# A change to a kernel

A Trainium2 kernel in raw Bass. Each change is traced through the code before it is run; then its result is given, and at the end why.

## The inputs

From the reference program:

~~~python
D_MODEL = 1024
BATCH = 1
SEQ = 256
DEPTH = 1
RET_HEADS = 8
RET_DK = 64
RET_DV = 128
RET_CHUNK = 128
ROPE_BASE = 10000.0
SB_HEADS = 8
SB_DH = 64
SB_BLOCK = 128
PEER_HEADS = 8
N_KEYS = 128
N_EXPERTS = N_KEYS * N_KEYS
PEER_TOPK = 16
PEER_DKEY = 256
PEER_CHUNK = 128
EPS = 1e-6
RET_QK = RET_HEADS * RET_DK
RET_V = RET_HEADS * RET_DV
SB_W = SB_HEADS * SB_DH
IN_SIZES = (RET_QK, RET_QK, RET_V, RET_V, SB_W, SB_W, SB_W, D_MODEL, D_MODEL)
IN_WIDTH = sum(IN_SIZES)
DEPTH_2 = 2
CHUNK = 64
N_MIXERS = 2
N_A_LAYERS = (DEPTH_2 + 1) // 2
N_B_LAYERS = DEPTH_2 // 2
SGU_CHUNK = 2 * CHUNK
SGU_HALF = D_MODEL
SGU_GROUPS = 16
SGU_GROUP_DIM = SGU_HALF // SGU_GROUPS
RWKV_HEAD_DIM = 64
RWKV_HEADS = D_MODEL // RWKV_HEAD_DIM
DECAY_LORA = 64
AAA_LORA = 64
GATE_LORA = 160
GN_EPS = 64e-5
N_SHIFT_MIX = 6
FFN_DIM = 2816
CONV_WIDTH = 3
RMS_EPS = 1e-6
_drawn_inputs = setup_inputs
def setup_inputs(seed=0):
    out = dict(first_inputs(seed))
    for name, value in second_inputs(seed + 1).items():
        if name != "x":
            out[name + "_2"] = value
    return out
def setup_inputs(seed=0):
    import zlib
    import numpy as np
    out = dict(_drawn_inputs(seed))
    spreads = {}
    factors = {'ret_k_norm': 2.995,
     'ret_group_norm': 2.78,
     'sb_q_norm': 3.978,
     'sb_k_norm': 4.257,
     'sgu_b_in_2': 3.666,
     'sgu_g_v_2': 5.213,
     'rwkv_w1_2': 8.0,
     'rwkv_w2_2': 8.0,
     'rwkv_a0_2': 3.331,
     'rwkv_a1_2': 8.0,
     'rwkv_a2_2': 8.0,
     'rwkv_k_k_2': 3.266,
     'rwkv_ln_w_2': 3.01,
     'rwkv_ln_b_2': 7.784,
     'ffn_conv_b_2': 3.216}
    for name, (base, spread) in spreads.items():
        noise = np.random.default_rng([zlib.crc32(name.encode()), seed]).standard_normal(out[name].shape)
        drawn = base * np.exp(spread * noise) if base else spread * noise
        out[name] = __import__('jax').numpy.asarray(drawn.astype(out[name].dtype))
    for name, factor in factors.items():
        out[name] = (out[name] * factor).astype(out[name].dtype)
    return out
~~~

## The kernel

This version passes the check below. Parts that the changes do not touch are left out, as marked.

~~~python
import numpy as np
import concourse.bass as bass
from concourse import mybir
P = 128
D = 1024
KT = D // P
SEQ = 256
TC = SEQ // P
HEADS = 8
DK = 64
DV = 128
N_KEYS = 128
# ... lines 13 to 16 left out
RCH = 64
NRC = SEQ // RCH
PAIRS = 8
# ... lines 20 to 34 left out
CONST_AT = {}
# ... lines 36 to 39 left out
CONST_W = _at
# ... lines 41 to 72 left out
class BankPlan:
# ... lines 74 to 79 left out
    def hold(self, names):
        self.held = {self.at[n][0] for n in names}
# ... lines 82 to 90 left out
class Steps:
    def __init__(self, eng, sem):
        self.eng, self.sem, self.n = eng, sem, 0
    def mark(self, ins):
        ins.then_inc(self.sem, 1)
        self.n += 1
    def sync(self):
        self.eng.wait_ge(self.sem, self.n)
# ... lines 99 to 101 left out
def build(nc, d_x, d_const, d_param, d_rows, d_ring, d_k12, d_u, d_v, d_up, d_down, d_brow, d_final, d_out, upto=99):
    plan = BankPlan()
    sems = {}
    def S(name):
        if name not in sems:
            sems[name] = nc.alloc_semaphore(name)
        return sems[name]
    base = (nc.sbuf_base + 31) // 32 * 32
    total = (nc.sbuf_base + nc.sbuf_bytes_remaining - base) // 4
    def view(name, at, shape, dt=F32):
        return nc.alloc_sbuf_tensor_at(name, [P] + list(shape), dt, offset=base + 4 * at)
# ... lines 113 to 129 left out
    XT_AT = at - KT * SEQ
# ... lines 131 to 133 left out
    EXTRA_AT = at
# ... lines 135 to 142 left out
    ARENA_AT = RING_AT + (RAW_SLOTS + HI_SLOTS) * UNIT_W
    BROW_W = 3072
    BROW_AT = total - BROW_W
# ... lines 146 to 150 left out
    def col(name, j, n=1):
        a = PARAM_AT[name] + j
        return param[:, a:a + n]
    warm = stat[:, 497:504]
# ... lines 155 to 222 left out
    MASKS_AT = CONST_AT["up_to"][0]
    onehot1 = view("onehot1", ROWS_AT, [4, N_KEYS])
    onehot2 = view("onehot2", ROWS_AT + 4 * N_KEYS, [4, N_KEYS])
    assert ROWS_AT + 2 * 4 * N_KEYS <= CONST_W
    GROUPS = SEQ // 4
    assert GROUPS == HALF_TILES and HALF_ROUND == PICK_ROUND + 2 == EXP_ROUND + 3
    a_hi = [view(f"a_hi{i}", XT_AT + SEQ * i, [SEQ], F32R) for i in range(2)]
    a_hi_f = [t[:, :].bitcast(F32) for t in a_hi]
    a_lo = [view(f"a_lo{i}", XT_AT + 512 + SEQ * i, [SEQ], F32R) for i in range(2)]
    b_v = view("b_v", BROW_AT, [D])
    b_s = view("b_s", BROW_AT + 1024, [8, P])
    ln_w = view("ln_w", BROW_AT + 2048, [PAIRS, DK])
    ln_b = view("ln_b", BROW_AT + 2560, [PAIRS, DK])
# ... lines 236 to 251 left out
    assert first_slots == [[2, 3], [0, 1]]
# ... lines 253 to 273 left out
    rT, kT, kkT = (r_k_a[:, i, :, :] for i in range(3))
    sgT, aaT, gT = unit("sgT", 9), unit("aaT", 6), unit("gT", 7)
    vst = unit("vst", 8, (NRC, PAIRS, DK))
    bonusT = unit("bonusT", 0)
    vtok = XN
    ssT, kfT, rateT = unit("ssT", 8), kT, bonusT
# ... lines 280 to 282 left out
    incT = view("incT", XT_AT, [KT, SEQ])
# ... lines 284 to 287 left out
    by_head = lambda name, at_, n=1: view(name, at_, [PAIRS, DK] if n == 1 else [PAIRS, n, DK])
    MX_AT, SG_AT = ARENA_AT + 2048, ARENA_AT + 2048 * 9
    pair_at = [HI_AT + 4096, HI_AT, MX_AT, XN_AT]
    token_at = [raw_at[4], HI_AT + 2048, MX_AT + 2048, XN_AT + 2048]
    rb_x = [by_head(f"rb_x{c}", w, 2) for c, w in enumerate(pair_at)]
    rk_ak = [by_head(f"rk_ak{c}", w + 1024, 2) for c, w in enumerate(pair_at)]
    m_inv, btok, ktok = ([by_head(f"{n}{c}", w + 512 * i) for c, w in enumerate(token_at)] for i, n in enumerate(("m_inv", "btok", "ktok")))
    lane_at = [[raw_at[0] + 512 * i for i in range(4)] + [SG_AT, SG_AT + 512], [raw_at[1] + 512 * i for i in range(6)],
               [raw_at[1] + 3072 + 512 * i for i in range(6)]]
    last_hi = view("last_hi", MX_AT, [UNIT_W], F32R)
    m_ex, m_y, m_x2, m_y2, m_x4, m_y4 = ([by_head(f"{n}{e}", w[i]) for e, w in enumerate(lane_at)] for i, n in enumerate(("m_ex", "m_y", "m_x2", "m_y2", "m_x4", "m_y4")))
    st = [by_head("st0", EXTRA_AT), by_head("st1", SG_AT + 1024)]
    rhs8 = by_head("rhs8", EXTRA_AT + 512)
    u8 = by_head("u8", EXTRA_AT + 1024)
# ... lines 302 to 304 left out
    assert COMPACT_AT + 3 * P <= MASKS_AT
    ident_c = view("ident_c", CONST_AT["iota"][0], [DK])
    compact = [(iu_su[:, 0, :], "iu"), (iu_su[:, 1, :], "su"), (iu_su16[:, 0, :], "iu"), (iu_su16[:, 1, :], "su16"),
               (eu_c[:, :], "eu"), (sl16_c[:, :], "sl16"), (ident_c[:, :], "ident")]
    ys = const[:, DECAY_AT:DECAY_AT + 2048].rearrange("p (c m v) -> p c m v", c=NRC, m=PAIRS)
# ... lines 310 to 315 stand in the diff
        return slice(DK * par, DK * par + DK)
    def of_chunk(t, c):
        return lambda r, p: t[r, p, c * RCH:(c + 1) * RCH]
# ... lines 319 to 336 left out
    def wait_filled(eng, name):
        b, _, fills = plan.at[name]
        eng.wait_ge(filled[b], fills)
        return PS[b]
    def wait_drained(eng, name):
        b, k, _ = plan.at[name]
        eng.wait_ge(drained[b], k + 1)
    def drain(name, ins):
        ins.then_inc(drained[plan.at[name][0]], 1)
# ... lines 346 to 377 left out
    def bc(ap, shape):
        return ap.to_broadcast([P] + list(shape))
    with nc.Block() as block:
        @block.tensor
        def _(pe):
            mm = nc.tensor.matmul
            def fill(name, fills=1):
                b, k, _ = plan.take(name, fills)
# ... lines 386 to 388 left out
            def full(name, ins):
                ins.then_inc(filled[plan.at[name][0]], 1)
            def release_when_filled(n, name):
                b, _, fills = plan.at[name]
# ... lines 393 to 400 left out
            def transposes_of_tokens(i, c):
                banks = [2 * c, 2 * c + 1] if i in split_by_token else range(4)
                for b in banks:
                    fills = 1 if i in split_by_token else 2
                    o = PS[plan.at[("xt", i, b)][0]] if c and fills == 2 else fill(("xt", i, b), fills)
# ... lines 406 to 660 left out
            def hidden(t, q, first, wide=False):
                o = PS[q % 4]
                if first and q < 4:
                    pe.wait_ge(drained[q], plan.uses[q])
# ... lines 665 to 698 left out
            for b in (6, 7):
                pe.wait_ge(drained[b], plan.uses[b])
# ... lines 701 to 787 left out
            def feed_forward(l):
# ... lines 789 to 792 left out
                for b in set(range(8)) - turned:
                    pe.wait_ge(drained[b], plan.uses[b])
# ... lines 795 to 860 left out
            plan.next = 0
            transposes_of_norm(4)
            plan.hold([("xt", 4, b) for b in range(4)])
# ... lines 864 to 893 left out
            for b in range(4):
                if b == 0:
                    hi_arrived("R")(KT - 1)
                    lo_arrived("R")(KT - 1)
# ... lines 898 to 908 stand in the diff
            pe.wait_ge(S("mix_ready"), KT * (MIX.index("G") + 1))
            o = fill(("lg",))
# ... lines 911 to 933 left out
            def add_products(o, lhs, rhs, ps=range(PAIRS), width=DK, first=True, last=True, closed=True):
# ... lines 935 to 948 left out
            a_of, r_of, b_of, k_of, n_of = (lambda c, t=t: of_chunk(t, c) for t in (kkT, rT, aaT, kfT, bonusT))
# ... lines 950 to 952 left out
            v_of = lambda c: lambda r, p: vst[r, c, p, :]
# ... lines 954 to 1013 left out
            def step_add(c):
# ... lines 1015 to 1018 left out
                full_by_heads(("ds", c), add_products(o, bt_of(c), by_pair(u8), closed=False, first=False))
            def step_out(c):
                o = fill(("y_", c), 2)
                add_products(o, r_of(c), by_pair(st[c % 2]), closed=False, last=False)
                add_products(o, rk_of(c), v_of(c), closed=False, first=False, last=False)
                made(c, "u")
                full_by_heads(("y_", c), add_products(o, rb_of(c), by_pair(u8), closed=False, first=False))
# ... lines 1026 to 1031 stand in the diff
            for c in first:
                squares(c, c)
            for c in first:
# ... lines 1035 to 1053 left out
            c = NRC - 1
# ... lines 1055 to 1081 left out
            def turned(th):
                pe.wait_ge(S("ys_ready"), 2 * th + 2)
# ... lines 1084 to 1117 left out
            for th in range(2):
                turned(th)
                plan.next = 2 * th
# ... lines 1121 to 1127 left out
        def _(sp):
# ... lines 1129 to 1166 left out
            if upto >= 4:
# ... lines 1168 to 1177 left out
                for n in range(RAW_SLOTS):
                    if upto >= 5 and n == 0:
                        sp.wait_ge(S("gates_applied"), GROUPS)
                        sp.dma_start(const[:, MASKS_AT:], d_const[:, MASKS_AT:]).then_inc(S("masks_loaded"), 16)
# ... lines 1182 to 1185 left out
            if upto >= 5:
# ... lines 1187 to 1189 left out
                sp.dma_start(ln_w[:, :, :], d_brow[:, 1024:1536].rearrange("p (m v) -> p m v", m=8)).then_inc(S("ln_loaded"), 16)
                sp.dma_start(ln_b[:, :, :], d_brow[:, 1536:2048].rearrange("p (m v) -> p m v", m=8)).then_inc(S("ln_loaded"), 16)
# ... lines 1192 to 1224 left out
            if upto >= 7:
# ... lines 1226 to 1230 left out
                    elif n == UNIT_AT["LORA1"] + 4:
                        sp.wait_ge(S("down_done"), FBLOCKS)
                    load(n, free=n < UNIT_AT["LORA1"] + RAW_SLOTS)
# ... lines 1234 to 1240 stand in the diff
                        sp.dma_start(vst[RCH * par:RCH * par + RCH, c, :, :], src).then_inc(S("vst_loaded"), 16)
                wait_filled(sp, ("tt", NRC - 2))
                for n in range(UNIT_AT["WO"], N_UNITS - 1):
                    load(n)
                wait_filled(sp, ("y_", 0))
                load(N_UNITS - 1)
                wait_filled(sp, ("y_", NRC - 1))
# ... lines 1248 to 1265 left out
        def _(act):
            A = nc.scalar.activation
            step = Steps(act, S("act_steps"))
            def norm_sums(i, before_last=None):
                if i in (0, 2, 3, 4, 6):
                    act.wait_ge(S("warm_ready"), 1)
                    A(warm[:, i:i + 1], warm[:, i:i + 1], ACT.Sqrt)
                order = norm_order(i)
                for n, (c, j) in enumerate(order):
# ... lines 1275 to 1278 left out
                    A(XN[:, c, w], X[:, c, w], ACT.Square, scale=1.0 / 32, accum_out=norm_ss(i, c, j)).then_inc(S("norm_ss"), 1)
# ... lines 1280 to 1283 left out
            def hi_of(name, dst, gain=None):
                o = wait_filled(act, name)
                for m in range(2):
                    scale = 1.0 if gain is None else col(gain[0], gain[1] + m)
                    t = A(dst[:, m, :], o[:, m * SEQ:(m + 1) * SEQ], ACT.Copy, scale=scale)
                t.then_inc(S("turned_hi"), 1)
                hi_made[name] = len(hi_made) + 1
            def norm_split(i, gain, banks=range(4)):
                hi = xu_hi if i in (1, 3, 5) else x_hi
                for b in banks:
                    o = wait_filled(act, ("xt", i, b))
                    for k, w, part in turned_parts(i, b, o):
                        t = A(hi[:, k, w], part, ACT.Copy, scale=col(gain, k))
                    t.then_inc(S("x_hi_ready"), 1)
            made = [0]
            def units_ahead(last):
                while made[0] <= last:
# ... lines 1301 to 1308 left out
                    A(hi_tile(h)[:, :], unit_raw[SLOT_OF[n]][:, :], ACT.Copy).then_inc(S("unit_hi_ready"), 1)
            def copy(name, dst):
                o = wait_filled(act, name)
                drain(name, A(dst, o[:, :], ACT.Copy))
# ... lines 1313 to 1316 left out
            A(unit_hi[0][:, 0:1024], unit_raw[0][:, 0:1024], ACT.Copy).then_inc(S("first_half_hi_ready"), 1)
            wait_loaded(act, 0)
            A(unit_hi[0][:, 1024:], unit_raw[0][:, 1024:], ACT.Copy).then_inc(S("unit_hi_ready"), 1)
# ... lines 1320 to 1324 left out
            def gated(j):
                for c in range(TC):
                    o = wait_filled(act, ("proj", j, c))
                    drain(("proj", j, c), A(proj[:, c, j * 512:(j + 1) * 512], o[:, :], ACT.Silu if j < 9 else ACT.Sigmoid))
            def rows_squared(p):
                for n in range(2):
# ... lines 1331 to 1333 left out
                    for c in range(TC):
                        at_ = 400 + 2 * h + c
                        A(ret_junk[:, 2 * n + c, :], o[:, c * DV:(c + 1) * DV], ACT.Square, accum_out=stat[:, at_:at_ + 1]).then_inc(S("ret_squared"), 1)
                act.wait_ge(S("ret_squared"), 4 * p + 4)
                w = slice(416 + 4 * p, 420 + 4 * p)
                A(stat[:, w], stat[:, 400 + 4 * p:404 + 4 * p], ACT.Sqrt, scale=1.0 / DV, bias=eps).then_inc(S("ret_sd"), 1)
            def retention_hi(b):
                hi_of(("rt", b), ret_hi[:, 2 * b:2 * b + 2, :], ("ret_group_norm", 2 * b))
            for j in range(N_WIN):
# ... lines 1343 to 1348 left out
                if upto >= 2 and j in (0, 1, 4, 5):
# ... lines 1350 to 1352 left out
                    for c in range(TC):
                        o = wait_filled(act, ("proj", j, c))
                        A(tmp[:, 0, c * 512:(c + 1) * 512], o[:, :], ACT.Square).then_inc(S("qk_squared"), 1)
# ... lines 1356 to 1371 left out
                if upto >= 2 and j in (0, 1, 4, 5):
                    act.wait_ge(S("qk_ms"), s + 1)
                    A(stat[:, 128 + 16 * s:144 + 16 * s], stat[:, 64 + 16 * s:80 + 16 * s], ACT.Sqrt, scale=1.0 / DK, bias=eps).then_inc(S("qk_sd"), 1)
# ... lines 1375 to 1414 left out
            def hidden_lo_part(t, q):
                act.wait_ge(S("hidden_filled"), t + 1)
                A(hidden_lo[:, :], PS[q % 4][:, 0:SEQ], ACT.Copy).then_inc(S("hidden_lo_ready"), 1)
# ... lines 1418 to 1422 left out
            def hidden_round(i, first=False):
                for q in range(ROWS_RING):
# ... lines 1425 to 1429 left out
                    A(rows_hi[q % 2][:, :], rows_raw[q][:, :], ACT.Copy).then_inc(S("u_hi_ready"), 1)
# ... lines 1431 to 1440 left out
            def half_round(i, first=False):
                for q in range(ROWS_RING):
# ... lines 1443 to 1448 left out
                    A(rows_hi[q % 2][:, :], rows_raw[q][:, :], ACT.Copy).then_inc(S("u_hi_ready"), 1)
# ... lines 1450 to 1461 left out
            def output_round(i, first=False):
                for q in range(ROWS_RING):
# ... lines 1464 to 1467 left out
                    A(rows_hi[q % 2][:, :], rows_raw[q][:, :], ACT.Copy).then_inc(S("v_hi_ready"), 1)
# ... lines 1469 to 1471 left out
                    A(a_hi[q % 2][:, :], table[:, t, :], ACT.Copy).then_inc(S("a_hi_ready"), 1)
# ... lines 1473 to 1488 left out
            for j in range(2):
                units_ahead(UNIT_AT["SV"] + 4 + 2 * j)
                for c in range(TC):
                    wait_drained(act, ("sv", j, c))
                    step.mark(A(vv[:, c, j * 512:(j + 1) * 512], vv[:, c, j * 512:(j + 1) * 512], ACT.Gelu))
            step.sync()
            for c in range(TC):
                A(sq_junk[:, c, :], vv[:, c, :], ACT.Square, accum_out=stat[:, 432 + c:433 + c]).then_inc(S("vv_ss"), 1)
# ... lines 1497 to 1499 left out
            for b in range(4):
                o = wait_filled(act, ("su", b))
                for m in range(2):
                    t = A(uT[:, 2 * b + m, :], o[:, m * SEQ:(m + 1) * SEQ], ACT.Gelu, bias=col("b_u", 2 * b + m))
                drain(("su", b), t)
            units_ahead(UNIT_AT["SOUT"])
            for b in range(4):
# ... lines 1507 to 1509 left out
                A(y_hi[:, 2 * b:2 * b + 2, :], PS[plan.at[("sp", b)][0]][:, :], ACT.Copy).then_inc(S("y_hi_ready"), 1)
# ... lines 1511 to 1514 left out
            def feed_forward(l):
# ... lines 1516 to 1518 left out
                def hi_up(n, s, turn, half=None):
                    for v in range(2) if half is None else (half,):
                        act.wait_ge(S(f"up{s}{v}_loaded"), turn + (before[s] + 16))
                        A(whole(up_hi[s][v]), whole(up_raw[l][s][v]), ACT.Copy).then_inc(S(f"up_hi{v}_ready"), 1)
                def hi_down(n, s, turn):
                    act.wait_ge(S(f"down{s}_loaded"), turn + (before[s] + 16))
                    A(whole(down_hi[s]), whole(down_raw[s]), ACT.Copy).then_inc(S("down_hi_ready"), 1)
                def block_(n, s, first):
                    if not first:
                        act.wait_ge(S("h_raw_ready"), n + (base_ - 1))
                    for j in range(4):
                        act.wait_ge(S("up_filled"), n * 4 + (4 * base_ + j + 1))
                        A(acc[:, s, j, :], PS[j][:, 0:SEQ], ACT.Copy).then_inc(S("tap2_ready"), 1)
                        act.wait_ge(S("z_added"), n * 4 + (4 * base_ + j + 1))
                        tap = lambda k: param[:, bass.ds(n * 16 + (at_ + 4 * j + k), 1)]
                        A(acc[:, s, j, :], PS[j][:, SEQ:], ACT.Identity, scale=tap(2), bias=tap(3)).then_inc(S("tap2_ready"), 1)
# ... lines 1535 to 1537 left out
                    A(whole(h_hi[s]), whole(h_raw[s]), ACT.Copy).then_inc(S("h_hi_ready"), 1)
# ... lines 1539 to 1569 left out
            for b in range(4):
                o = wait_filled(act, ("xt", 4, b))
                A(XT[:, 2 * b:2 * b + 2, :], o[:, :].rearrange("p (m t) -> p m t", m=2), ACT.Copy).then_inc(S("xt_copied"), 1)
            def mix_hi_of(name):
                _, x, _ = mixes[MIX.index(name)]
                for k in range(KT):
                    act.wait_ge(S("mix_ready"), KT * MIX.index(name) + k + 1)
                    A(splits[name][0][:, k, :], x[:, k, :], ACT.Copy, scale=col("norm_mix1", k)).then_inc(S("mx_hi_ready"), 1)
            mix_hi_of("K")
            units_ahead(UNIT_AT["K"] + 1)
            o = wait_filled(act, ("lora1",))
# ... lines 1581 to 1586 stand in the diff
                copy(("k", b), kT[:, 2 * b:2 * b + 2, :])
                for name, dst, bias in (("w2", sgT, "w0"), ("a2", aaT, "a0")):
                    o = wait_filled(act, (name, b))
                    for m in range(2):
                        t = A(dst[:, 2 * b + m, :], o[:, m * SEQ:(m + 1) * SEQ], ACT.Sigmoid, bias=col(bias, 2 * b + m))
# ... lines 1592 to 1602 stand in the diff
            mix_hi_of("V")
            units_ahead(UNIT_AT["R"] + 3)
            copy(("r", 1), rT[:, 2:4, :])
            wait_loaded(act, UNIT_AT["GATE1"])
            g1 = unit_raw[SLOT_OF[UNIT_AT["GATE1"]]]
            for k in range(KT):
                w = g1[:, k * 160:(k + 1) * 160]
                t = A(w, w, ACT.Copy, scale=col("norm_mix1", k))
            t.then_inc(S("gate1_scaled"), 1)
            act.wait_ge(S("mix_ready"), len(mixes) * KT)
            for b in range(4):
                wait_drained(act, ("a2", b))
            act.wait_ge(S("one_less_ka_ready"), 1)
# ... lines 1616 to 1623 stand in the diff
            units_ahead(UNIT_AT["V"] + 1)
            copy(("r", 3), rT[:, 6:8, :])
            units_ahead(UNIT_AT["V"] + 2)
            o = wait_filled(act, ("lg",))
            A(lora[:, 2, :], o[:, 0:SEQ], ACT.Sigmoid)
            act.wait_ge(S("lora_zeroed"), 1)
            drain(("lg",), A(lora[0:32, 3, :], o[0:32, SEQ:2 * SEQ], ACT.Sigmoid))
            units_ahead(UNIT_AT["V"] + 3)
            act.wait_ge(S("cl_ready"), 1)
            A(incT[:, :, :], clT[:, :, :], ACT.Exp, scale=-DECAY_SCALE).then_inc(S("exp_ready"), 1)
            act.wait_ge(S("cl_before_ready"), 1)
            A(sgT[:, :, :], sgT[:, :, :], ACT.Exp, scale=DECAY_SCALE).then_inc(S("exp_ready"), 1)
            A(decT[:, :, :], clT[:, :, :], ACT.Exp, scale=DECAY_SCALE).then_inc(S("exp_ready"), 1)
# ... lines 1637 to 1640 left out
            for m in range(KT):
                t = A(bonusT[:, m, :], bonusT[:, m, :], ACT.Copy, scale=col("r_k", m))
# ... lines 1643 to 1652 left out
            def out_rows(c):
                copy(("y_", c), ys[:, c, :, :])
# ... lines 1655 to 1667 left out
            def bonus_sums(c):
                o = wait_filled(act, ("bo", c))
                drain(("bo", c), A(bonus[:, c, :], o[:, 0:PAIRS], ACT.Copy))
# ... lines 1671 to 1679 left out
            last = range(NRC - 1, NRC)
# ... lines 1681 to 1688 left out
            def rows_deviation(c):
                act.wait_ge(S("ys_ms"), c + 1)
                at_ = 128 + PAIRS * c
                A(stat[:, at_:at_ + PAIRS], stat[:, at_:at_ + PAIRS], ACT.Sqrt).then_inc(S("ys_sd"), 1)
# ... lines 1693 to 1696 left out
            by_token(NRC - 1)
            bonus_sums(NRC - 1)
# ... lines 1699 to 1702 left out
            def yg_hi_of(th):
                for b in range(2):
                    act.wait_ge(S("yg_ready"), 2 * th + b + 1)
                    o = PS[plan.at[("yt", th, b)][0]]
                    A(yg_hi[:, 4 * b:4 * b + 4, th * P:(th + 1) * P], o[:, :].rearrange("p (j t) -> p j t", j=4), ACT.Copy).then_inc(S("yg_hi_ready"), 1)
            yg_hi_of(0)
            wait_drained(act, ("y_", NRC - 1))
            A(ysq[:, NRC - 1, :, :], ys[:, NRC - 1, :, :], ACT.Square).then_inc(S("last_squared"), 1)
            rows_deviation(NRC - 1)
# ... lines 1712 to 1717 left out
        def _(ve):
            V = nc.vector
            step = Steps(ve, S("dve_steps"))
            V.memset(eps, EPS)
            V.memset(warm[:, :], 1.0).then_inc(S("warm_ready"), 1)
# ... lines 1723 to 1755 left out
            def lo_of(name, dst, hi, gain=None):
# ... lines 1757 to 1765 left out
                drain(name, t)
            def norm_split(i, gain, x_lo_):
                hi = xu_hi if i in (1, 3, 5) else x_hi
                for b in turn_order.get(i, range(4)):
# ... lines 1770 to 1773 left out
                    drain(("xt", i, b), t)
            def copy(name, dst):
                o = wait_filled(ve, name)
                drain(name, V.tensor_copy(dst, o[:, :]))
            def add_rows(name):
                def add(c, j):
                    o = wait_filled(ve, (name, j, c))
                    x = X[:, c, j * 512:(j + 1) * 512]
                    drain((name, j, c), V.tensor_tensor(x, o[:, :], x, ALU.add))
# ... lines 1783 to 1788 left out
            def head_norm(s):
# ... lines 1790 to 1802 left out
                if s >= 2:
                    for c in range(TC):
                        drain(("proj", j, c), V.tensor_tensor(y[c], x[c], gain, ALU.mult))
# ... lines 1806 to 1825 left out
                for c in range(TC):
                    drain(("proj", j, c), V.tensor_tensor(y[c][:, :, second], part(c, 1), x[c][:, :, second], ALU.add))
# ... lines 1828 to 1833 left out
            def decayed(h):
# ... lines 1835 to 1838 left out
                drain(("rs", h), V.tensor_tensor(PT[:, h % 2, SEQ:384], o[:, SEQ:384], decay[:, h, 0:P], ALU.mult))
            def stick_logits(half):
                if half:
                    ve.wait_ge(S("stick_w_ready"), half)
                for h in range(4):
# ... lines 1844 to 1847 left out
                    drain(("zs", 4 * half + h), V.tensor_scalar(Z[:, h, P:2 * P], o[:, P:2 * P], DK ** -0.5, None, ALU.mult))
# ... lines 1849 to 1853 left out
            def stick_weights(half):
                for h in range(4):
                    o = wait_filled(ve, ("cum", 4 * half + h))
                    drain(("cum", 4 * half + h), V.tensor_tensor(Z[:, h, :], Z[:, h, :], o[:, 0:384], ALU.subtract))
                wait_drained(ve, ("cum", 4 * half + 3))
                V.tensor_copy(stat[:, 480:481], C("ones")[:, 0:1]).then_inc(S("stick_log_ready"), 1)
            def stick_out(half):
                two = slice(2 * half, 2 * half + 2)
                lo_of(("sb", half), sb_lo[:, two, :], sb_hi[:, two, :])
            def centred(p):
# ... lines 1864 to 1868 left out
                for h in (2 * p, 2 * p + 1):
                    y = rows_of(h)
                    V.scalar_tensor_tensor(y, bc(sums(h).unsqueeze(2), [TC, DV]), -1.0 / DV, y, ALU.mult, ALU.add).then_inc(S("ret_centred"), 1)
            def scaled_and_gated(p):
                ve.wait_ge(S("ret_sd"), p + 1)
                step(V.reciprocal(stat[:, 448 + 4 * p:452 + 4 * p], stat[:, 416 + 4 * p:420 + 4 * p]))
                for h in (2 * p, 2 * p + 1):
# ... lines 1876 to 1881 left out
                    drain(("ry", h), t)
            def retention_lo(b):
                two = slice(2 * b, 2 * b + 2)
# ... lines 1885 to 1909 left out
            def mixed_lo(b):
                two = slice(2 * b, 2 * b + 2)
# ... lines 1912 to 1914 left out
            for j in range(2):
                for c in range(TC):
                    wait_drained(ve, ("proj", 9 + j, c))
                    o = wait_filled(ve, ("ya", j, c))
                    drain(("ya", j, c), V.tensor_tensor(half_rows(c, j), o[:, :], gates(GA, c, j), ALU.mult))
            for j in range(2):
                for c in range(TC):
# ... lines 1922 to 1925 left out
                    drain(("yb", j, c), V.tensor_tensor(half_rows(c, j), o[:, :], half_rows(c, j), ALU.add))
# ... lines 1927 to 1956 left out
            for c in range(TC):
# ... lines 1958 to 1976 left out
                V.tensor_tensor(g4, best[:, c, :, :], bc(best[:, c, :, 0:1], [HEADS, TOPK]), ALU.subtract).then_inc(S("margin_ready"), 1)
# ... lines 1978 to 1991 left out
            for c in range(TC):
# ... lines 1993 to 1996 left out
                V.tensor_tensor(g4, g4, bc(stat[:, 464:472].unsqueeze(2), [HEADS, TOPK]), ALU.mult).then_inc(S("pick_ready"), 1)
            for c in range(TC):
# ... lines 1999 to 2001 left out
                drain(("pk", c), V.tensor_copy(pickT[2][:, c * P:(c + 1) * P], o[:, 2 * P:3 * P]))
# ... lines 2003 to 2062 left out
            for j in range(2):
                for c in range(TC):
                    o = wait_filled(ve, ("sv", j, c))
                    drain(("sv", j, c), V.tensor_tensor(vv[:, c, j * 512:(j + 1) * 512], o[:, :], b_v[:, j * 512:(j + 1) * 512], ALU.add))
            wait_loaded(ve, UNIT_AT["WS"])
            ve.wait_ge(S("masks_loaded"), 16)
            V.tensor_tensor(ws[:, :, :], unit_raw[SLOT_OF[UNIT_AT["WS"]]][:, :].rearrange("p (g t) -> p g t", g=16), bc(C("up_to").unsqueeze(1), [16, P]), ALU.mult).then_inc(S("ws_ready"), 1)
# ... lines 2070 to 2077 left out
            def y_lo_of(b):
                ve.wait_ge(S("y_hi_ready"), b + 1)
                drain(("sp", b), V.tensor_tensor(y_lo[:, 2 * b:2 * b + 2, :], PS[plan.at[("sp", b)][0]][:, :],
# ... lines 2081 to 2143 left out
            for b in range(4):
                o = wait_filled(ve, ("xt", 4, b))[:, :].rearrange("p (m t) -> p m t", m=2)
                turned += [o[:, 0, :], o[:, 1, :]]
                two = slice(2 * b, 2 * b + 2)
                ve.wait_ge(S("xt_copied"), b + 1)
                V.tensor_tensor(XX[:, two, 1:SEQ], o[:, :, 0:SEQ - 1], XT[:, two, 1:SEQ], ALU.subtract).then_inc(S("xx_ready"), 1)
                V.tensor_scalar(XX[:, two, 0:1], XT[:, two, 0:1], -1.0, None, ALU.mult).then_inc(S("xx_ready"), 1)
            ve.wait_ge(S("xx_ready"), 8)
            def mixed(name):
                _, x, mu = mixes[MIX.index(name)]
                for k in range(KT):
                    t = V.scalar_tensor_tensor(x[:, k, :], XX[:, k, :], col("mu", 8 * mu + k), turned[k], ALU.mult, ALU.add)
                    t.then_inc(S("mix_ready"), 1)
            def mix_lo_of(name):
                hi, lo = splits[name]
                _, x, _ = mixes[MIX.index(name)]
                for k in range(KT):
                    ve.wait_ge(S("mx_hi_ready"), KT * SPLIT.index(name) + k + 1)
                    V.scalar_tensor_tensor(lo[:, k, :], x[:, k, :], col("norm_mix1", k), hi[:, k, :].bitcast(F32), ALU.mult, ALU.subtract).then_inc(S("mx_lo_ready"), 1)
            mixed("K")
            mix_lo_of("K")
            V.tensor_scalar(one_less_ka, col("k_a", 0, KT), -1.0, 1.0, ALU.mult, ALU.add).then_inc(S("one_less_ka_ready"), 1)
# ... lines 2166 to 2172 left out
            V.tensor_tensor_scan(flat(clT), starts[:, :], flat(sgT), 0.0, ALU.mult, ALU.add).then_inc(S("cl_ready"), 1)
            wait_filled(ve, ("k", 3))
            mixed("V")
            for b in range(4):
                ve.wait_ge(S("mix_ready"), KT * len(mixes))
                drain(("xt", 4, b), V.tensor_copy(stat[:, 482 + b:483 + b], C("ones")[:, 0:1]))
# ... lines 2179 to 2198 stand in the diff
            step.sync()
            ve.wait_ge(S("bonus_scaled"), 1)
            V.tensor_copy(stat[:, 481:482], C("ones")[:, 0:1]).then_inc(S("chunks_ready"), 1)
            eight = lambda o: o[:, :].rearrange("p (m v) -> p m v", m=PAIRS)
            lane = lambda c: c % 3
            def step_copy(c, name, dst):
                o = wait_filled(ve, (name, c))
                drain((name, c), V.tensor_copy(dst[:, :, :], eight(o)))
            def step_state(c):
                o = eight(wait_filled(ve, ("ds", c)))
                step(V.tensor_tensor(o, o, st[c % 2][:, :, :], ALU.add))
                drain(("ds", c), V.tensor_tensor(st[(c + 1) % 2][:, :, :], o, bc(dec_end[:, :, c:c + 1], [PAIRS, DK]), ALU.mult))
            each = lambda a, c: stat[:, a + PAIRS * c:a + PAIRS * (c + 1)]
            def rows_mean(c):
                wait_drained(ve, ("y_", c))
# ... lines 2214 to 2218 left out
                V.tensor_scalar(each(128, c), each(96, c), 1.0 / DK, GN_EPS, ALU.mult, ALU.add).then_inc(S("ys_ms"), 1)
            def rows_squares(c):
                rows_variance(c, (S("rows_squared"), c + 1))
            def rows_scaled(c):
                ve.wait_ge(S("ys_sd"), c + 1)
                step(V.reciprocal(each(96, c), each(128, c)))
# ... lines 2225 to 2231 stand in the diff
            def masked_pairs(c, name, dst, masks, across=None):
                for b in range(2):
                    o = wait_filled(ve, (name, c, b))
                    two = o[:, :].rearrange("p (j n v) -> p j n v", j=4, n=2)
                    h = slice(4 * b, 4 * b + 4)
                    t = V.tensor_tensor(dst[:, h, :, :], two, bc(masks[:, :, :].unsqueeze(1), [4, 2, DK]), ALU.mult)
                    if across is not None:
                        step.mark(t)
                        t = V.tensor_tensor(across[:, h, :], two[:, :, 1, :], bc(eu_c[:, :].unsqueeze(1), [4, DK]), ALU.mult)
                    drain((name, c, b), t)
# ... lines 2242 to 2246 left out
            def summed(c, name, after=None):
# ... lines 2248 to 2251 left out
                drain((name, c), V.tensor_tensor(r, eight(o), r, ALU.add))
# ... lines 2253 to 2265 left out
            for c in first:
                step_copy(c, "m", m_y[lane(c)])
# ... lines 2268 to 2272 left out
            c = NRC - 1
            x_and_y(c)
            step_copy(0, "rhs", rhs8)
            step_copy(0, "u", u8)
# ... lines 2277 to 2281 left out
            step_copy(1, "rhs", rhs8)
            rows_mean(0)
            k_with_both(c)
            step_copy(1, "u", u8)
            step_copy(c, "m", m_y[lane(c)])
# ... lines 2287 to 2290 left out
            step_copy(2, "rhs", rhs8)
            summed(c, "tt", "w")
            rows_scaled(0)
            step_copy(2, "u", u8)
            rows_mean(1)
# ... lines 2296 to 2304 stand in the diff
                    o = wait_filled(ve, ("yt", th, b))[:, :].rearrange("p (j t) -> p j t", j=4)
                    V.tensor_tensor(o, o, gT[:, 4 * b:4 * b + 4, th * P:(th + 1) * P], ALU.mult).then_inc(S("yg_ready"), 1)
            def yg_lo_of(th):
                for b in range(2):
                    ve.wait_ge(S("yg_hi_ready"), 2 * th + b + 1)
                    w = (slice(None), slice(4 * b, 4 * b + 4), slice(th * P, (th + 1) * P))
                    o = PS[plan.at[("yt", th, b)][0]][:, :].rearrange("p (j t) -> p j t", j=4)
                    drain(("yt", th, b), V.tensor_tensor(yg_lo[w], o, yg_hi[w].bitcast(F32), ALU.subtract))
# ... lines 2313 to 2322 stand in the diff
            rows_scaled(2)
            step.sync()
            rows_scaled(c)
            yg_of(1)
            yg_lo_of(1)
# ... lines 2328 to 2333 left out
        def _(g):
# ... lines 2335 to 2351 left out
            def norm_done(i):
                g.wait_ge(S("xn_ready"), 4 * i + 4)
            norm_done(0)
            units_lo(UNIT_AT["WQ"])
            norm_done(1)
# ... lines 2357 to 2403 left out
            norm_done(2)
# ... lines 2405 to 2407 left out
            def feed_forward(l):
# ... lines 2409 to 2415 left out
                norm_done(3 + 2 * l)
# ... lines 2417 to 2430 left out
            step = Steps(g, S("pool_steps"))
            TT = nc.gpsimd.tensor_tensor
            gain = col("norm_mix1", 0, KT)
            for j, mu in enumerate((1, 4)):
                step.mark(TT(lora_mix[:, :, j], col("mu", 8 * mu, KT), gain, ALU.mult))
            step.sync()
            wait_loaded(g, UNIT_AT["LORA1"])
            TT(lora1[:, 1, :, :, :], lora1[:, 0, :, :, :], bc(lora_mix.unsqueeze(3), [KT, 2, DK]), ALU.mult).then_inc(S("lora1_scaled"), 1)
            g.wait_ge(S("lora1_scaled"), 1)
            TT(lora1[:, 0, :, :, :], lora1[:, 0, :, :, :], bc(gain.unsqueeze(2).unsqueeze(3), [KT, 2, DK]), ALU.mult).then_inc(S("lora1_scaled"), 1)
            nc.gpsimd.memset(lora[:, 3, :], 0.0).then_inc(S("lora_zeroed"), 1)
            g.wait_ge(S("masks_loaded"), 16)
            for dst, name in compact:
# ... lines 2444 to 2449 stand in the diff
                wait_drained(g, ("r", b))
            nc.gpsimd.tensor_tensor(bonusT[:, :, :], rT[:, :, :], kfT[:, :, :], ALU.mult).then_inc(S("bonus_ready"), 1)
            wait_filled(g, ("g2", 3))
            nc.gpsimd.memset(st[0][:, :, :], 0.0).then_inc(S("state_zeroed"), 1)
            def rows_centred(c):
                y = ys[:, c, :, :]
                g.wait_ge(S("rows_mean_ready"), c + 1)
                mean = stat[:, 64 + PAIRS * c:64 + PAIRS * (c + 1)]
                step(TT(y, y, bc(mean.unsqueeze(2), [PAIRS, DK]), ALU.subtract))
                TT(ysq[:, c, :, :], y, y, ALU.mult).then_inc(S("rows_squared"), 1)
# ... lines 2460 to 2482 stand in the diff
def _constants():
    out = np.zeros((P, CONST_W), np.float32)
# ... lines 2485 to 2511 left out
def _layout(inputs):
# ... lines 2513 to 2536 left out
    assert ring.shape == (N_UNITS, P, UNIT_W)
# ... lines 2538 to 2541 left out
    params += [column(f[f"rwkv_{n}_2"][0].reshape(-1)) for n in ("w0", "a0", "k_k", "k_a", "r_k")]
# ... lines 2543 to 2546 left out
    assert params.shape == (P, PARAM_W)
# ... lines 2548 to 2555 left out
    ln = [parity(f[f"rwkv_ln_{n}_2"][0].reshape(PAIRS, 2, DK).transpose(1, 0, 2).reshape(2, -1)) for n in "wb"]
# ... lines 2557 to 2576 left out
~~~

## The check

Each version is built for the chip and then run in the instruction-level simulator with its race detector on. The run must end, and the outputs must be finite and agree with the reference within bounds. A version can fail by a data race, a semaphore race, a deadlock, NaN or inf, wrong values, a read of memory that it has not written, or a refusal by the build. The simulator fills memory that was never written with NaN and refuses most reads of bytes that still belong to an earlier tile.

## Change 1, to the kernel above

~~~diff
--- before.py
+++ after.py
@@ -310,6 +310,7 @@
     ygT = unit("ygT", 0)
     yg_lo, yg_hi = unit("yg_lo", 0, dt=F32R), unit("yg_hi", 2, dt=F32R)
     ysq = view("ysq", BROW_AT, [NRC, PAIRS, DK])
+    shift = view("shift", XT_AT, [NRC, PAIRS, DK])
     dec_end = stat[:, 256:256 + 32].rearrange("p (m c) -> p m c", m=PAIRS)
     bonus = stat[:, 320:320 + 32].rearrange("p (c m) -> p c m", c=NRC)
     def head(par):
@@ -898,11 +899,11 @@
                 cols("r", UNIT_AT["R"] + b, b, *splits["R"])
                 if b == 0:
                     pe.wait_ge(S("masks_loaded"), 16)
-                    pe.wait_ge(S("kk_sq_ready"), 1)
                     for n in range(4):
+                        pe.wait_ge(S("kk_sq_ready"), n + 1)
                         o = fill(("kn", n))
                         full(("kn", n), mm(o[:, :], C("head_ones"), ssT[:, 2 * n:2 * n + 2, :], start=True, stop=True))
-                    plan.hold([])
+                    plan.hold([("kn", n) for n in range(4)])
                     plan.next = plan.at[("xt", 4, 0)][0]
             g1 = unit_raw[SLOT_OF[UNIT_AT["GATE1"]]]
             pe.wait_ge(S("gate1_scaled"), 1)
@@ -1026,6 +1027,7 @@
             pe.wait_ge(S("vst_loaded"), 16 * 8)
             pe.wait_ge(S("state_zeroed"), 1)
             pe.wait_ge(S("chunks_ready"), 1)
+            plan.hold([])
             first = range(3)
             for c in first:
                 x_and_y(c)
@@ -1234,7 +1236,7 @@
                 for c in range(TC):
                     for j in range(2):
                         wait_drained(sp, ("v", j, c))
-                sp.wait_ge(S("kk_ready"), 1)
+                sp.wait_ge(S("kk_ready"), 8)
                 for c in range(NRC):
                     for par in range(2):
                         src = vtok[RCH * (c % 2):RCH * (c % 2) + RCH, c // 2, :].rearrange("p (m q v) -> p m q v", m=PAIRS, q=2)[:, :, par, :]
@@ -1581,6 +1583,7 @@
             A(lora[0:64, 0, :], o[0:64, 0:SEQ], ACT.Tanh)
             drain(("lora1",), A(lora[64:128, 0, :], o[64:128, 0:SEQ], ACT.Copy))
             units_ahead(UNIT_AT["K"] + 2)
+            A(warm[:, 5:6], warm[:, 5:6], ACT.Sigmoid)
             mix_hi_of("R")
             for b in range(4):
                 units_ahead((UNIT_AT["K"] + 3, UNIT_AT["R"], UNIT_AT["R"] + 1, UNIT_AT["R"] + 1)[b])
@@ -1592,11 +1595,13 @@
                     drain((name, b), t)
             for b in range(4):
                 wait_drained(act, ("k", b))
+            wait_filled(act, ("k", 3))
             for m in range(KT):
-                t = A(kkT[:, m, :], kT[:, m, :], ACT.Copy, scale=col("k_k", m))
-            step(t)
-            wait_filled(act, ("k", 3))
-            A(ssT[:, :, :], kkT[:, :, :], ACT.Square).then_inc(S("kk_sq_ready"), 1)
+                t = A(ssT[:, m, :], kT[:, m, :], ACT.Square, scale=col("k_k", m))
+                if m % 2:
+                    t.then_inc(S("kk_sq_ready"), 1)
+            for m in range(KT):
+                A(kkT[:, m, :], kT[:, m, :], ACT.Copy, scale=col("k_k", m))
             units_ahead(UNIT_AT["R"] + 2)
             copy(("r", 0), rT[:, 0:2, :])
             act.wait_ge(S("cl_ready"), 1)
@@ -1616,8 +1621,7 @@
             for m in range(KT):
                 t = A(rateT[:, m, :], aaT[:, m, :], ACT.Identity, scale=col("k_a", m), bias=one_less_ka[:, m:m + 1])
             t.then_inc(S("rate_ready"), 1)
-            for b in range(4):
-                wait_drained(act, ("kn", b))
+            act.wait_ge(S("kk_ready"), 4)
             A(ssT[:, :, :], ssT[:, :, :], ACT.Sqrt).then_inc(S("kk_sd"), 1)
             units_ahead(UNIT_AT["V"])
             copy(("r", 2), rT[:, 4:6, :])
@@ -2179,20 +2183,31 @@
             mix_lo_of("V")
             ve.wait_ge(S("cl_ready"), 1)
             V.tensor_tensor(sgT[:, :, :], clT[:, :, :], sgT[:, :, :], ALU.subtract).then_inc(S("cl_before_ready"), 1)
+            by_bank = lambda b: wait_filled(ve, ("kn", b))[:, :].rearrange("p (m t) -> p m t", m=2)
+            two = lambda t, b: t[:, 2 * b:2 * b + 2, :]
             for b in range(4):
-                o = wait_filled(ve, ("kn", b))
-                drain(("kn", b), V.tensor_scalar(ssT[:, 2 * b:2 * b + 2, :], o[:, :].rearrange("p (m t) -> p m t", m=2), 1e-24, None, ALU.max))
+                V.tensor_scalar(two(ssT, b), by_bank(b), 1e-24, None, ALU.max).then_inc(S("kk_ready"), 1)
             ve.wait_ge(S("rate_ready"), 1)
             V.tensor_tensor(kfT[:, :, :], kT[:, :, :], rateT[:, :, :], ALU.mult).then_inc(S("kf_ready"), 1)
             ve.wait_ge(S("kk_sd"), 1)
-            step(V.reciprocal(ssT[:, :, :], ssT[:, :, :]))
-            V.tensor_tensor(kkT[:, :, :], kkT[:, :, :], ssT[:, :, :], ALU.mult).then_inc(S("kk_ready"), 1)
-            ve.wait_ge(S("kk_ready"), 1)
-            step(V.tensor_tensor(aaT[:, :, :], aaT[:, :, :], kkT[:, :, :], ALU.mult))
+            for b in range(4):
+                V.reciprocal(by_bank(b), two(ssT, b)).then_inc(S("kk_ready"), 1)
+            ve.wait_ge(S("kk_ready"), 8)
+            for b in range(4):
+                step.mark(V.tensor_tensor(by_bank(b), two(kkT, b), by_bank(b), ALU.mult))
+            step.sync()
             ve.wait_ge(S("exp_ready"), 3)
-            step.mark(V.tensor_tensor(aaT[:, :, :], aaT[:, :, :], incT[:, :, :], ALU.mult))
-            step.mark(V.scalar_tensor_tensor(kkT[:, :, :], kkT[:, :, :], -1.0, sgT[:, :, :], ALU.mult, ALU.mult))
+            for b in range(4):
+                step.mark(V.scalar_tensor_tensor(two(kkT, b), by_bank(b), -1.0, two(sgT, b), ALU.mult, ALU.mult))
+            step.sync()
+            for b in range(4):
+                step.mark(V.tensor_tensor(by_bank(b), two(aaT, b), by_bank(b), ALU.mult))
+            step.sync()
+            for b in range(4):
+                drain(("kn", b), V.tensor_tensor(two(aaT, b), by_bank(b), two(incT, b), ALU.mult))
             step.mark(V.tensor_copy(dec_end, decT[:, :, :].rearrange("p m (c t) -> p m c t", t=RCH)[:, :, :, RCH - 1]))
+            for b in range(4):
+                wait_drained(ve, ("kn", b))
             ve.wait_ge(S("bonus_ready"), 1)
             step.mark(V.tensor_tensor(rT[:, :, :], rT[:, :, :], decT[:, :, :], ALU.mult))
             step.mark(V.tensor_tensor(kfT[:, :, :], kfT[:, :, :], incT[:, :, :], ALU.mult))
@@ -2225,7 +2240,7 @@
                 ve.wait_ge(S("rows_shift_ready"), c + 1)
                 y = ys[:, c, :, :]
                 step(V.tensor_tensor(y, y, bc(each(96, c).unsqueeze(2), [PAIRS, DK]), ALU.mult))
-                V.tensor_tensor(y, y, vst[:, c, :, :], ALU.add).then_inc(S("ys_ready"), 1)
+                V.tensor_tensor(y, y, shift[:, c, :, :], ALU.add).then_inc(S("ys_ready"), 1)
             def masked(c, name, dst, mask):
                 o = wait_filled(ve, (name, c))
                 drain((name, c), V.tensor_tensor(dst[:, :, :], eight(o), bc(mask[:, :].unsqueeze(1), [PAIRS, DK]), ALU.mult))
@@ -2296,9 +2311,9 @@
             step_state(2)
             rows_squares(1)
             step_copy(c, "rhs", rhs8)
+            rows_scaled(1)
+            step_copy(c, "u", u8)
             rows_mean(2)
-            step_copy(c, "u", u8)
-            rows_scaled(1)
             rows_squares(2)
             def yg_of(th):
                 for b in range(2):
@@ -2313,10 +2328,10 @@
             for b in range(4):
                 wait_drained(ve, ("g2", b))
             yg_of(0)
+            yg_lo_of(0)
             o = eight(wait_filled(ve, ("y_", c)))
             step(V.tensor_reduce(each(64, c), o, AX, ALU.add))
             step(V.tensor_scalar(each(64, c), each(64, c), 1.0 / DK, None, ALU.mult))
-            yg_lo_of(0)
             drain(("y_", c), V.tensor_tensor(ys[:, c, :, :], o, bc(each(64, c).unsqueeze(2), [PAIRS, DK]), ALU.subtract))
             rows_variance(c, (S("last_squared"), 1))
             step.mark(V.tensor_tensor(ys[:, c, :, :], ys[:, c, :, :], ln_w[:, :, :], ALU.mult))
@@ -2444,6 +2459,7 @@
                 nc.gpsimd.tensor_tensor(dst, C(name)[:, 0:DK], C(name)[:, DK:P], ALU.add).then_inc(S("compact_ready"), 1)
             step(nc.gpsimd.memset(starts[:, :], 1.0))
             nc.gpsimd.memset(starts[:, :].rearrange("p (n t) -> p n t", t=RCH)[:, :, 0:1], 0.0).then_inc(S("starts_ready"), 1)
+            norm_done(4)
             units_lo(UNIT_AT["WO"])
             g.wait_ge(S("kf_ready"), 1)
             for b in range(4):
@@ -2460,23 +2476,26 @@
                 g.wait_ge(S("rows_squared"), c + 1)
                 step(TT(y, y, ln_w[:, :, :], ALU.mult))
             def rows_shift(c):
-                wait_filled(g, ("y_", c))
                 wait_drained(g, ("bo", c))
-                step(TT(vst[:, c, :, :], vst[:, c, :, :], bc(bonus[:, c, :].unsqueeze(2), [PAIRS, DK]), ALU.mult))
-                TT(vst[:, c, :, :], vst[:, c, :, :], ln_b[:, :, :], ALU.add).then_inc(S("rows_shift_ready"), 1)
+                step(TT(shift[:, c, :, :], vst[:, c, :, :], bc(bonus[:, c, :].unsqueeze(2), [PAIRS, DK]), ALU.mult))
+                TT(shift[:, c, :, :], shift[:, c, :, :], ln_b[:, :, :], ALU.add).then_inc(S("rows_shift_ready"), 1)
             g.wait_ge(S("ln_loaded"), 32)
             def first_sum(c):
                 for b in range(2):
                     wait_drained(g, ("x", c, b))
                 TT(m_inv[c][:, :, :], rb_x[c][:, :, 1, :], bc(ident_c[:, :].unsqueeze(1), [PAIRS, DK]), ALU.add).then_inc(S("r1_ready"), 1)
             g.wait_ge(S("compact_ready"), len(compact))
-            for c in range(NRC):
+            for c in range(NRC - 1):
                 first_sum(c)
+            for c in range(NRC - 1):
+                rows_shift(c)
+            first_sum(NRC - 1)
             for c in range(NRC):
                 if c < NRC - 1:
                     rows_centred(c)
-                rows_shift(c)
-                if c != 1:
+                if c == 1:
+                    rows_shift(NRC - 1)
+                else:
                     units_lo(UNIT_AT["WO"] + (2, 0, 3, 4)[c])
             if upto >= 8:
                 feed_forward(1)
~~~

### Trace

1. Hunks in order.
 - `shift`: a view of 4*8*64 = 2048 words at `XT_AT`, the bytes of `incT`.
 - PE: `kn` matmuls wait `kk_sq_ready` n+1; the hold moves from the `xt` banks to the `kn` banks, with `plan.hold([])` later, after `chunks_ready`.
 - SP: the `vst` load waits `kk_ready` 8.
 - ACT: a Sigmoid on `warm[:, 5:6]`; `ssT` squared directly from `kT`, `kkT` made afterwards; the Sqrt waits `kk_ready` 4.
 - DVE: normalised kk lives in the four `kn` PSUM banks; drains come later.
 - DVE: `rows_scaled` adds `shift` instead of `vst`; `rows_scaled(1)` and `step_copy(c, "u")` now precede `rows_mean(2)`; `yg_lo_of(0)` is earlier.
 - Pool: `norm_done(4)` added; `rows_shift` writes `shift`, loses its `wait_filled(g, ("y_", c))`, and moves: chunks 0 to 2 before `rows_centred(0)`, chunk 3 at loop trip c=1.

2. `shift` over `incT`. Could Pool write `shift` while DVE still reads `incT`? The last printed readers are `aaT = by_bank * incT` and `kfT * incT`. `step.sync()` follows, then `chunks_ready`; PE waits `chunks_ready` before `x_and_y`; Pool reaches `rows_shift(0)` only after `first_sum(0..2)`, which waits `("x", c, b)` drained. The size is 2048 words, equal to `KT * SEQ`, so it stops at the end of that region. This overlap closes through that chain. `vst` is now only read by Pool, and its load is covered by PE's `vst_loaded` wait on the same chain, so the dropped `y_` wait is not needed to protect PE's reads of `vst`.

3. Squares. `A(ssT[:, m, :], kT[:, m, :], ACT.Square, scale=col("k_k", m))` follows the four `wait_drained(act, ("k", b))`. The increment at m=1, 3, 5, 7 gives values 1 to 4; PE at n=0 needs m=0,1, at n=3 needs m=6,7. ScalarE's queue is strict FIFO by the Trainium skill (PSUM page), so the pair is written. `kkT` is written after, with no increment of its own. DVE reads it only after `kk_sd`, raised by a later Sqrt in the same FIFO, so that read closes.

4. `kk_ready` counts. Four `max` ops give 1 to 4, then ACT's Sqrt runs, then `kk_sd` reaches 1, then four reciprocals give 5 to 8. SP at 8 overwrites unit 8 (`ssT` and `vst`) after the last reciprocal has read it. No wait can be met by the wrong increment, because 5 depends on `kk_sd`, which depends on 4.

5. PSUM operands. `V.tensor_tensor(by_bank(b), two(kkT, b), by_bank(b), ALU.mult)` has one PSUM input; so do the `kkT` op with `sgT`, the `aaT` product and the `incT` product. The PSUM page allows at most one PSUM tensor input on VectorE and 4-byte writes; both hold. Values: bank = 1/norm, then kk/norm, then `kkT = -bank * sgT`, then bank = aa * bank, then `aaT = bank * incT`; syncs sit between. This agrees with the removed arithmetic. `drain(("kn", b), ...)` still fires once per bank.

6. Held banks. Does holding `kn` starve PE? `xt` 4 was held while `kn` was filled, so `kn` took the other four banks. Later fills, starting at the `xt` 4 bank, have those four. DVE drains `xt` 4 before it waits for `kn`, and ACT's printed copies of `r` need only `kk_ready` 4. The fill order and drains of `v` and `g2` are left out, so four-bank service for those two cannot be confirmed. After `chunks_ready`, all `kn` banks are drained, so releasing the hold there is safe.

7. Warm cell. `warm[:, 5:6]` was set by the memset that raises `warm_ready`, already waited by ACT in `norm_sums(0)`; the printed list `(0, 2, 3, 4, 6)` leaves cell 5 unused.

8. Pool order after the move. The new sequence is `first_sum(0..2)`, `rows_shift(0)`, `(1)`, `(2)`, `first_sum(3)`, `rows_centred(0)`, units, `rows_centred(1)`, `rows_shift(3)`, `rows_centred(2)`, units, units. `rows_shift_ready` is therefore 3 before `rows_centred(0)` starts. What did that semaphore order before? In the old loop `rows_shift(c)` followed `rows_centred(c)`, whose final line is `step(TT(y, y, ln_w[:, :, :], ALU.mult))` on `ys[:, c]`. So `rows_shift_ready` c+1 also told DVE that the gain multiply was complete.

9. DVE for chunk 0. `rows_scaled(0)` is fully printed: `ve.wait_ge(S("ys_sd"), c + 1)`, reciprocal, `ve.wait_ge(S("rows_shift_ready"), c + 1)`, then `step(V.tensor_tensor(y, y, bc(each(96, c)...), ALU.mult))`, which reads and writes `ys[:, 0]`.
 - `ys_sd` 1 comes from ACT after `ys_ms` 1, from DVE after `rows_squared` 1, raised by Pool's `TT(ysq[:, c, :, :], y, y, ALU.mult)`.
 - Pool then waits the same `rows_squared` 1 and starts `y *= ln_w`.
 - So from `rows_squared` 1 two branches leave: Pool's gain write, and DVE variance, ACT Sqrt, DVE reciprocal and scaling write. `rows_shift_ready` >= 1 was satisfied earlier and joins nothing.

10. Does another wait join the branches? The gain op is wrapped in `step`, which increments `pool_steps`, waited on by Pool itself. The next printed Pool increment DVE could consume is `rows_squared` 2, and `rows_mean(1)`, which leads to it, is issued after `rows_scaled(0)`; the later ones follow it. `r1_ready` 4 comes from `first_sum(3)`, before `rows_centred(0)`. No printed line orders Pool's write of `ys[:, 0]` before DVE's.

11. Chunks 1 and 2. `rows_scaled(1)` needs `rows_shift_ready` 2, already present, and `rows_squared` 2 again precedes the gain multiply. `rows_scaled(2)` needs 3, also present; the only later increment is 4, after `rows_centred(1)`, so it says nothing about chunk 2. Chunk 3's gain is applied by DVE itself, followed by `step.sync()`, and closes there.

12. Remaining moves. `rows_mean(2)` formerly ran before `step_copy(c, "u")` and waited ACT's `y_` 2 drain, so that drain never needed the chunk 3 `u` copy. ACT's place for `rows_deviation(1)` is left out. `yg_lo_of(0)` needs `yg_hi_ready` 2, which ACT gives in `yg_hi_of(0)` before it waits for `y_` 3 drained, so no cycle appears there. `norm_done(4)` asks `xn_ready` 20, which depends on the norm preceding all of this.

13. Weighing. The PSUM rewrite and the `incT` overlay close; the bank hold is partly unseen. The certain fault is the lost join: Pool's `y * ln_w` and DVE's `y * rstd` both read and write `ys[:, c]` for c = 0, 1, 2 with nothing ordering them. This does not depend on timing for a detector that follows semaphores, and the values could even come out right by luck. The forecast is a data race, met first at chunk 0.

Verdict before the run: it fails with a data race (chance of passing: 5 in 100).

### Result

The version failed with a data race.

~~~text
RaceCondition: Single-core race (core 0)
READ(const_49) without proper synchronization with prior op WRITE(const_49) which is Pool instruction #450, but this READ is only synchronized with Pool instructions through #449.
Prior Instruction I-15112 :  PL TensorTensor wait:S[rows_squared]>=1 out=[dt.float32@const_49_set+384:[[3712, 128], [1, 512]]] in=[dt.float32@const_49_set+384:[[3712, 128], [1, 512]], dt.float32@ln_w_130_set:[[512, 128], [1, 512]]] op=AluOpType.mult  update:S[pool_steps]++1
Current Instruction I-13982 : DVE TensorTensor wait:S[rows_shift_ready]>=1 out=[dt.float32@const_49_set+384:[[3712, 128], [1, 512]]] in=[dt.float32@const_49_set+384:[[3712, 128], [1, 512]], dt.float32@stat_56_set+96:[[512, 128], [1, 8], [0, 64]]] op=AluOpType.mult  update:S[dve_steps]++1
~~~

## Trying a fix

Steps 8 to 11 found this fault: Pool #450 is the `ln_w` multiply, and the DVE scaling with `rows_shift_ready` >= 1 covers only through #449. The gain must signal; counting it on that semaphore gives 4, 5 and 7, with `rows_shift(3)` giving 6.

~~~diff
--- before.py
+++ after.py
@@ -2238,5 +2238,5 @@
                 ve.wait_ge(S("ys_sd"), c + 1)
                 step(V.reciprocal(each(96, c), each(128, c)))
-                ve.wait_ge(S("rows_shift_ready"), c + 1)
+                ve.wait_ge(S("rows_shift_ready"), (4, 5, 7, 7)[c])
                 y = ys[:, c, :, :]
                 step(V.tensor_tensor(y, y, bc(each(96, c).unsqueeze(2), [PAIRS, DK]), ALU.mult))
@@ -2475,5 +2475,5 @@
                 TT(ysq[:, c, :, :], y, y, ALU.mult).then_inc(S("rows_squared"), 1)
                 g.wait_ge(S("rows_squared"), c + 1)
-                step(TT(y, y, ln_w[:, :, :], ALU.mult))
+                TT(y, y, ln_w[:, :, :], ALU.mult).then_inc(S("rows_shift_ready"), 1)
             def rows_shift(c):
                 wait_drained(g, ("bo", c))
~~~

Every scaling of chunks 0 to 2 now follows its gain, and count 7 also covers `shift` of chunk 3. No cycle is added: `rows_squares(c)` on DVE already needs the `rows_squared` count after which the gain runs. The main risk is a fault hidden behind this one, such as `rows_shift(3)` waiting for `bo` 3 while ACT's order is partly left out. A pass is more likely than not. Chance of passing: 80 in 100.

The patched version read memory that it had not written, or went out of bounds.

~~~text
RuntimeError: Attempt to read data for sbuf tensor shift_245 (id: 202) accessed memory that's potentially conflicting with
  - m_inv3_204 (line 112, 
~~~

### A second try, on top of the first

The first cause held: the race is gone, and a fault that it hid shows. The read of `shift` is refused because its bytes conflict with `m_inv3`; the message is cut there. `m_inv3`, `btok3` and `ktok3` start at `XN_AT + 2048`, 512 words each, likely `XT_AT`, so they likely cover three of the four 512-word chunks of `shift`. Pool runs `rows_shift(0)` before `first_sum(3)` writes `m_inv3`, and DVE reads afterwards. Step 2 checked only the earlier owner, `incT`. The line at fault is the placement of `shift`. A repair needs 2048 words that stay owned; no printed region is surely free, but `vst[:, c]` is, once `y_` of c is filled. That wait must return, with each shift after its chunk's gain, which again makes `rows_shift_ready` c+1 cover the gain.

~~~diff
--- before.py
+++ after.py
@@ -311,5 +311,4 @@
     yg_lo, yg_hi = unit("yg_lo", 0, dt=F32R), unit("yg_hi", 2, dt=F32R)
     ysq = view("ysq", BROW_AT, [NRC, PAIRS, DK])
-    shift = view("shift", XT_AT, [NRC, PAIRS, DK])
     dec_end = stat[:, 256:256 + 32].rearrange("p (m c) -> p m c", m=PAIRS)
     bonus = stat[:, 320:320 + 32].rearrange("p (c m) -> p c m", c=NRC)
@@ -2238,8 +2237,8 @@
                 ve.wait_ge(S("ys_sd"), c + 1)
                 step(V.reciprocal(each(96, c), each(128, c)))
-                ve.wait_ge(S("rows_shift_ready"), (4, 5, 7, 7)[c])
+                ve.wait_ge(S("rows_shift_ready"), c + 1)
                 y = ys[:, c, :, :]
                 step(V.tensor_tensor(y, y, bc(each(96, c).unsqueeze(2), [PAIRS, DK]), ALU.mult))
-                V.tensor_tensor(y, y, shift[:, c, :, :], ALU.add).then_inc(S("ys_ready"), 1)
+                V.tensor_tensor(y, y, vst[:, c, :, :], ALU.add).then_inc(S("ys_ready"), 1)
             def masked(c, name, dst, mask):
                 o = wait_filled(ve, (name, c))
@@ -2475,9 +2474,10 @@
                 TT(ysq[:, c, :, :], y, y, ALU.mult).then_inc(S("rows_squared"), 1)
                 g.wait_ge(S("rows_squared"), c + 1)
-                TT(y, y, ln_w[:, :, :], ALU.mult).then_inc(S("rows_shift_ready"), 1)
+                step(TT(y, y, ln_w[:, :, :], ALU.mult))
             def rows_shift(c):
+                wait_filled(g, ("y_", c))
                 wait_drained(g, ("bo", c))
-                step(TT(shift[:, c, :, :], vst[:, c, :, :], bc(bonus[:, c, :].unsqueeze(2), [PAIRS, DK]), ALU.mult))
-                TT(shift[:, c, :, :], shift[:, c, :, :], ln_b[:, :, :], ALU.add).then_inc(S("rows_shift_ready"), 1)
+                step(TT(vst[:, c, :, :], vst[:, c, :, :], bc(bonus[:, c, :].unsqueeze(2), [PAIRS, DK]), ALU.mult))
+                TT(vst[:, c, :, :], vst[:, c, :, :], ln_b[:, :, :], ALU.add).then_inc(S("rows_shift_ready"), 1)
             g.wait_ge(S("ln_loaded"), 32)
             def first_sum(c):
@@ -2488,13 +2488,10 @@
             for c in range(NRC - 1):
                 first_sum(c)
-            for c in range(NRC - 1):
-                rows_shift(c)
             first_sum(NRC - 1)
             for c in range(NRC):
                 if c < NRC - 1:
                     rows_centred(c)
-                if c == 1:
-                    rows_shift(NRC - 1)
-                else:
+                rows_shift(c)
+                if c != 1:
                     units_lo(UNIT_AT["WO"] + (2, 0, 3, 4)[c])
             if upto >= 8:
~~~

No later tile takes `vst`, and the `y_` wait keeps Pool's write behind PE's reads. One `rows_shift_ready` count per chunk, after a synced gain, joins both writers of `ys`. The PSUM rewrite and the other moves stay. The risk is `rows_scaled(1)`, now before `step_copy(c, "u")`: it needs `y_` 1, already drained for `rows_mean(1)`, and `bo` 1, so no cycle shows. Left-out ACT order and a later hidden fault remain; a pass is likely. Chance of passing: 82 in 100.

The patched version passed the check.

The run confirms that both faults are gone together; it was not on a chip, and no hunk was tested alone. The placement of `m_inv3` at `XT_AT` rests on left-out lines. That no later tile takes `vst` before its last read rests on left-out lines too; the kernel before the change uses `vst` in the same way and passes. "each shift after its chunk's gain" and "after a synced gain" fail for chunk 3, whose gain is on DVE. The patch cures both faults. It gives up the separate `shift` buffer and the early shifts of all four chunks, and brings back the old Pool order and the `y_` wait for that part; the PSUM rewrite stays.

## Why change 1 failed

The rule, from the overview page of the Trainium skill: engines run independently, and only semaphores order the accesses of two engines to the same bytes. Before the change, the order of `rows_centred(c)` and `rows_shift(c)` on Pool made one count stand for both.

The second fault has its own rule: a view laid over a region must be checked against each tile that takes those bytes between its write and its last read, not only against the previous owner. In the kernel before the change, `vst` kept its own bytes, and `wait_filled(g, ("y_", c))` put Pool's rewrite after PE's reads.

A chip has the same missing order, and the overview page calls unsynchronised access a real hazard. Whether the two branches would meet in time is not run.

The trace in hindsight. Steps 8 to 10 decided the race. The first result settles chunk 0 only; chunks 1 and 2 in step 11 follow from the code, not from a run of their own.

Step 2's chain holds for `incT`, but step 2 tested `shift` against `incT` only, and step 13's "the `incT` overlay close" does not make the place of `shift` safe: the first try's run showed a conflict with `m_inv3`. The trace named no second fault.

Step 6 is false in "ACT's printed copies of `r` need only `kk_ready` 4": `r` 0 and `r` 1 precede that wait, and `cl_ready` stands before `r` 1. Steps 6 and 12 admit left-out lines; the patched version's pass shows that its bank hold and its order complete in the simulator.

To carry over. When a producer is moved ahead of another operation on the same engine, check whether its semaphore also told the consumer that the other operation had finished; if so, the consumer has to learn of that operation in another way, for example by an increment on it and a wait, or by the old order back. When a result gets a new place, check the later owners of those bytes as well as the earlier one.
